# A change to a kernel

A Trainium2 kernel in Tile. Each change is traced through the code before it is run; then its result is given, and at the end why.

## The inputs

From the reference program:

~~~python
D_MODEL = 1024
BATCH = 1
SEQ = 256
DEPTH = 2
D_MIX = D_MODEL
D_CONV = D_MIX // 4
D_LRU = D_MIX // 4
D_ATTN = D_MIX // 2
CONV_KERNEL = 31
LRU_HEADS = 4
LRU_HEAD_DIM = D_LRU // LRU_HEADS
LRU_CONV = 4
LRU_C = 8.0
HEAD_DIM = 64
N_Q_HEADS = D_ATTN // HEAD_DIM
N_KV_HEADS = 2
GQA_REP = N_Q_HEADS // N_KV_HEADS
KV_DIM = N_KV_HEADS * HEAD_DIM
WINDOW = 128
BLOCK = 128
REL_BUCKETS = 32
REL_MAX_DIST = 128
D_FF = 2816
ALPHA = (2.0 * DEPTH) ** 0.25
BETA = (8.0 * DEPTH) ** -0.25
LN_EPS = 1e-5
D_IN = 2 * D_CONV + 2 * D_LRU + D_ATTN + 2 * KV_DIM
DEPTH_2 = 1
GRID_W = 64
CTX_LEN = 256
ATT_HEADS = 8
ATT_KV_HEADS = 2
ATT_GROUPS = ATT_HEADS // ATT_KV_HEADS
ATT_DIM = ATT_HEADS * HEAD_DIM
KV_DIM_2 = ATT_KV_HEADS * HEAD_DIM
ROPE_BASE = 10000.0
ATT_SCALE = HEAD_DIM ** -0.5
NEG_INF = -1e30
RWKV_HEADS = 8
RWKV_DIM = RWKV_HEADS * HEAD_DIM
DECAY_LORA = 64
ICL_LORA = 64
GATE_LORA = 128
GN_EPS = 64e-5
N_EXPERTS = 32
TOP_K = 4
D_EXPERT = D_MODEL
SWIGLU_LIMIT = 7.0
def setup_inputs(seed=0):
    out = dict(first_inputs(seed))
    for name, value in second_inputs(seed + 1).items():
        if name != "x":
            out[name + "_2"] = value
    return out
def setup_inputs(seed=0):
    import zlib
    import numpy as np
    out = dict(_drawn_inputs(seed))
    spreads = {}
    factors = {'conv_dw_b': 3.121,
     'conv_ln_b': 4.797,
     'lru_ba': 6.479,
     'lru_bx': 8.0,
     'attn_sinks': 8.0,
     'g_post_ffn_2': 4.015,
     'att_sinks_2': 8.0,
     'w2_f_2': 3.088,
     'ln_x_b_2': 3.653,
     'b_router_2': 2.857,
     'b_gate_up_2': 8.0,
     'b_down_2': 8.0}
    for name, (base, spread) in spreads.items():
        noise = np.random.default_rng([zlib.crc32(name.encode()), seed]).standard_normal(out[name].shape)
        drawn = base * np.exp(spread * noise) if base else spread * noise
        out[name] = jnp.asarray(drawn.astype(out[name].dtype))
    for name, factor in factors.items():
        out[name] = (out[name] * factor).astype(out[name].dtype)
    return out
~~~

## The kernel

This version passes the check below. Parts that the changes do not touch are left out, as marked.

~~~python
import math
from contextlib import ExitStack
import numpy as np
import concourse.bass as bass
import concourse.tile as tile
from concourse import mybir
from concourse._compat import with_exitstack
F32 = mybir.dt.float32
F32R = mybir.dt.float32r
I32 = mybir.dt.int32
AF = mybir.ActivationFunctionType
ALU = mybir.AluOpType
AX = mybir.AxisListType
PSUM = bass.MemoryType.PSUM
P = 128
# ... lines 16 to 18 left out
NB = DFF // 256
ALPHA = (2.0 * DEPTH) ** 0.25
LN_EPS = 1e-5
RMS_EPS = 1e-6
GN_EPS = 64e-5
CK = 31
NEG = -1e30
# ... lines 26 to 32 stand in the diff
C_GPRE, C_N = 103, 111
class Ctx:
    pass
def bc(ap, n, axis):
    s = list(ap.shape)
    idx = [slice(None)] * len(s)
    idx.insert(axis, None)
    s.insert(axis, n)
    return ap[tuple(idx)].to_broadcast(s)
@with_exitstack
def program(ctx: ExitStack, tc: tile.TileContext, a, out, dbg=None, upto=99, only=None):
    nc = tc.nc
    dbg = dbg or {}
    def tpool(**k):
        return tc.tile_pool(reuse_waits="tile", **k)
    V, S, G, T = nc.vector, nc.scalar, nc.gpsimd, nc.tensor
    def dump(name, ap):
# ... lines 50 to 57 stand in the diff
    ident = const("ident", [P, P], src=a["ident"])
    def mm3(o, lh, ll, rh, rl, start, stop):
        T.matmul(o, lh, rh, start=start, stop=False)
        T.matmul(o, lh, rl, start=False, stop=False)
        T.matmul(o, ll, rh, start=False, stop=stop)
    def rstd_of(pool, ssum, scale, eps, tag, n=1):
        v = pool.tile([P, n], F32, name=tag + "v", tag=tag + "v")
        G.tensor_scalar(v, ssum, scale, eps, op0=ALU.mult, op1=ALU.add)
        r = pool.tile([P, n], F32, name=tag + "r", tag=tag + "r")
        G.tensor_tensor(r, v, mhalf[:, :n], op=ALU.pow)
# ... lines 68 to 79 stand in the diff
            self.srcs, self.stg, self.hl, self.ahead = srcs, stg, hl, ahead
            self.n = 0
            self.t = {}
        def ensure(self, i):
            while self.n < min(i + 1, len(self.srcs)):
                src = self.srcs[self.n]
                w = src.shape[-1]
                f = self.stg.tile([P, 2048], F32, name="wst", tag="wst")
                nc.sync.dma_start(f[:, :w], src)
                h = self.hl.tile([P, 2048], F32R, name="wh", tag="wh")
                S.copy(h[:, :w], f[:, :w])
                l = self.hl.tile([P, 2048], F32R, name="wl", tag="wl")
                V.tensor_tensor(l[:, :w], f[:, :w], h[:, :w].bitcast(F32), op=ALU.subtract)
# ... lines 93 to 97 left out
    def second_consts(pool):
# ... lines 99 to 111 left out
        V.tensor_scalar(k.h, cc[:, C_W0:C_W0 + 16], 0.5, None, op0=ALU.mult)
        k.ka = pool.tile([P, 2, 4], F32, name="kah")
        V.tensor_scalar(k.ka[:, 0], cc[:, C_KA:C_KA + 4], 0.5, None, op0=ALU.mult)
        V.tensor_scalar(k.ka[:, 1], k.ka[:, 0], -1.0, 1.0, op0=ALU.mult, op1=ALU.add)
        k.mu0 = pool.tile([P, 15], F32, name="mu0")
        V.tensor_tensor(k.mu0, cc[:, C_MP:C_MP + 15], cc[:, C_MN:C_MN + 15], op=ALU.add)
        V.tensor_scalar(k.mu0, k.mu0, -1.0, 1.0, op0=ALU.mult, op1=ALU.add)
        return k
    def normed_T(pool, pst, xt, mod, dst_h, dst_l):
# ... lines 121 to 129 left out
        for c in range(8):
            ps = pst.tile([P, 512], F32, name="tp", tag="tp")
            for t in range(2):
                T.transpose(ps[:, t * P:(t + 1) * P], xs[t][:, c * P:(c + 1) * P], ident)
            f = pool.tile([P, 256], F32, name="hch", tag="hch", bufs=2)
            V.tensor_scalar(f, ps[:, :256], modc[:, mod, 0, c:c + 1], modc[:, mod, 1, c:c + 1],
                            op0=ALU.mult, op1=ALU.add)
            S.copy(dst_h[:, c], f)
            V.tensor_tensor(dst_l[:, c], f, dst_h[:, c].bitcast(F32), op=ALU.subtract)
# ... lines 139 to 145 left out
    def proj_tok(ps, w, t, hh, hl_, n=256, off=0):
# ... lines 147 to 151 left out
    def shifted(pool, k2, ps, ch, dst):
# ... lines 153 to 155 left out
        S.activation(z[:, 1:257], ps, AF.Identity, bias=cc[:, C_BIN + ch:C_BIN + ch + 1])
        V.tensor_scalar(dst, z[:, 1:257], k2.mu0[:, ch:ch + 1], None, op0=ALU.mult)
        V.scalar_tensor_tensor(dst, z[:, 0:256], cc[:, C_MP + ch:C_MP + ch + 1], dst, op0=ALU.mult, op1=ALU.add)
        V.scalar_tensor_tensor(dst, z[:, 2:258], cc[:, C_MN + ch:C_MN + ch + 1], dst, op0=ALU.mult, op1=ALU.add)
    CH = dict(wl=0, al=1, k=2, v=6, r=10, gl=14)
    def wkv(pool, psb, pst, k2, f, s_in, s_out, yT):
# ... lines 162 to 165 left out
        V.tensor_tensor(kkr, f.kT, bc(cc[:, C_KK:C_KK + 4], 256, 2), op=ALU.mult)
# ... lines 167 to 174 left out
        S.activation(rn, rn, AF.Exp, scale=-0.5)
        kkn = pool.tile([P, 4, 256], F32, name="kkn")
        V.tensor_tensor(kkn, kkr, rn, op=ALU.mult)
        AR, BKT, M, kd = [], [], [], []
        PC = pool.tile([P, 2, 4, 4], F32, name="PC")
        for d in range(2):
# ... lines 181 to 232 left out
            for p in range(4):
                for h in range(2):
                    hs = slice(64 * h, 64 * h + 64)
# ... lines 236 to 317 left out
        for k in range(4):
            cs = (k, 3 - k)
# ... lines 320 to 344 left out
            for d in range(2):
                for p in range(4):
                    for h in range(2):
                        hs = slice(64 * h, 64 * h + 64)
                        T.matmul(ps[hs, d, p], BK[d][:, cs[d], p, hs], UV[d][:, cs[d], P * p + 64 * h:P * p + 64 * h + 64],
                                 start=True, stop=True)
            if k < 3 or s_out is not None:
                sn = s_out if k == 3 else sts[k % 2]
                for h in range(2):
                    hs = slice(64 * h, 64 * h + 64)
                    src = ps[hs]
                    if st is not None:
                        src = pool.tile([P, 2, 4, 64], F32, name="sa", tag="e0")[hs]
# ... lines 358 to 360 left out
            if yT is not None:
                py = psb.tile([P, 2, 4, 64], F32, name="wb", tag="wb")
                for d in range(2):
                    for p in range(4):
                        T.matmul(py[:, d, p], st[:, d, p].rearrange("q h i -> q (h i)"), AR[d][:, 4 * p + cs[d], 1],
                                 start=d == p == 0, stop=False, skip_group_check=True)
                        for h in range(2):
                            hs = slice(64 * h, 64 * h + 64)
# ... lines 369 to 485 left out
    def block1():
        KF, KM = 0.25 / ALPHA, 1.0 / ALPHA
        EPS = LN_EPS / (ALPHA * ALPHA)
        with ExitStack() as p1:
# ... lines 490 to 493 left out
            pgu = p1.enter_context(tpool(name="p1g", bufs=2, space=PSUM))
# ... lines 495 to 564 left out
            def ffn_ht(t):
                st = state[t]
                pt = pst.tile([P, 4, P], F32, name="tp", tag="tp")
# ... lines 568 to 573 left out
            def ffn_down(l, ph, t, b):
                st = state[t]
                if b == 0:
                    st.acc = pac.tile([P, 2, 512], F32, name="acc", tag="acc")
# ... lines 578 to 594 left out
            def mixer_consts(l):
# ... lines 596 to 629 left out
                m.hs = per.tile([P, 2, 256], F32, name="hs", tag="hs")
# ... lines 631 to 652 left out
            def conv_in(l, t):
# ... lines 654 to 658 left out
                pt = pst.tile([P, 4, P], F32, name="tp", tag="tp")
# ... lines 660 to 670 left out
            def conv_out(l, t):
                m, st = mx, state[t]
                pt = pst.tile([P, 4, P], F32, name="tp", tag="tp")
# ... lines 674 to 682 left out
                pt = pst.tile([P, 4, P], F32, name="tp", tag="tp")
# ... lines 684 to 692 left out
            def kv_in(l, t):
# ... lines 694 to 698 left out
                pt = pst.tile([P, 4, P], F32, name="tp", tag="tp")
# ... lines 700 to 702 left out
            def lru(l, t):
# ... lines 704 to 707 left out
                pt = pst.tile([P, 4, P], F32, name="tp", tag="tp")
# ... lines 709 to 752 left out
            def attn(l, t):
# ... lines 754 to 757 left out
                pt = pst.tile([P, 4, P], F32, name="tp", tag="tp")
# ... lines 759 to 762 left out
                W = P * (t + 1)
# ... lines 764 to 780 left out
                po = pst.tile([P, 4, P], F32, name="tp", tag="tp")
# ... lines 782 to 795 left out
                st.yh = per.tile([P, 8, P], F32R, name="yh", tag=f"xh{t}")
                st.yl = per.tile([P, 8, P], F32R, name="yl", tag=f"xl{t}")
                split(st.yh[:, 4:8], st.yl[:, 4:8], po)
                split(st.yh[:, 2:4], st.yl[:, 2:4], st.av[:, 2])
            def wout(l, t, i):
                st = state[t]
                if i == 3:
                    st.acc = pac.tile([P, 2, 512], F32, name="acc", tag="acc")
# ... lines 804 to 842 left out
    def block2(hf):
        with ExitStack() as p2:
# ... lines 845 to 939 left out
            with ExitStack() as pw:
# ... lines 941 to 945 left out
                for t in range(2):
                    po = pst.tile([P, 4, P], F32, name="tp", tag="tp")
                    for c in range(4):
# ... lines 949 to 951 left out
                        ob = P - P * t
# ... lines 953 to 965 left out
                        for g in range(2):
# ... lines 967 to 971 left out
                            (S.copy if g else V.tensor_copy)(pT, pp)
                            for b in range(4):
                                T.matmul(po[64 * g:64 * g + 64, c], vall[:, b, 64 * g:64 * g + 64], pT[:, b],
                                         start=b == 0, stop=b == 3)
                    S.copy(ah[:, :, t * P:(t + 1) * P], po)
                    V.tensor_tensor(al_[:, :, t * P:(t + 1) * P], po, ah[:, :, t * P:(t + 1) * P].bitcast(F32), op=ALU.subtract)
                g2 = ap_.tile([P, 512], F32, name="g2")
                nc.scalar.dma_start(g2, a["g2"])
                S.activation(gl, gl, AF.Tanh, scale=0.5)
                V.tensor_scalar(gl, gl, 1.0, 0.5, op0=ALU.add, op1=ALU.mult)
                ynT = ap_.tile([P, 4, 256], F32, name="ynT")
                for t in range(2):
                    ps = pst.tile([P, 4, P], F32, name="tp", tag="tp")
                    for p in range(4):
                        T.transpose(ps[:, p], yT[:, p, t * P:(t + 1) * P], ident)
# ... lines 987 to 991 left out
                    V.tensor_tensor(yc, pv, bc(st_[:, 0], 64, 2), op=ALU.subtract)
# ... lines 993 to 996 left out
                    V.tensor_tensor(yc, yc, bc(r, 64, 2), op=ALU.mult)
                    ps = pst.tile([P, 4, P], F32, name="tp", tag="tp")
                    ycf = yc.rearrange("q h i -> q (h i)")
                    for p in range(4):
                        T.transpose(ps[:, p], ycf[:, p * P:(p + 1) * P], ident)
                    for p in range(4):
                        V.tensor_scalar(ynT[:, p, t * P:(t + 1) * P], ps[:, p], cc[:, C_LW + p:C_LW + p + 1],
                                        cc[:, C_LB + p:C_LB + p + 1], op0=ALU.mult, op1=ALU.add)
                for p in range(4):
# ... lines 1006 to 1012 left out
                    S.copy(rh[:, p], o)
                    V.tensor_tensor(rl[:, p], o, rh[:, p].bitcast(F32), op=ALU.subtract)
            dump("atT", ah.bitcast(F32))
            dump("rwT", rh.bitcast(F32))
            with ExitStack() as pw:
                mp = pw.enter_context(tpool(name="p2m", bufs=1))
                stg = pw.enter_context(tpool(name="p2n", bufs=1))
                hlp = pw.enter_context(tpool(name="p2o", bufs=2))
# ... lines 1021 to 1023 left out
                for j in range(8):
                    ps = psb.tile([P, 2, 256], F32, name="wb", tag="wb")
                    h, l = stream.get(j // 2)
                    for i, (yh, yl) in enumerate(((ah, al_), (rh, rl))):
                        for k in range(4):
                            o = 256 * (4 * i + k) + P * (j % 2)
                            T.matmul(ps[:, i], h[:, o:o + P], yh[:, k], start=k == 0, stop=False)
                            T.matmul(ps[:, i], h[:, o:o + P], yl[:, k], start=False, stop=False)
                            T.matmul(ps[:, i], l[:, o:o + P], yh[:, k], start=False, stop=k == 3)
# ... lines 1033 to 1036 left out
                    S.copy(mh[:, j], m0[:, 0])
                    V.tensor_tensor(ml[:, j], m0[:, 0], mh[:, j].bitcast(F32), op=ALU.subtract)
                rows = mp.tile([P, 3, D], F32, name="rows")
                make_rows(mp, pst, "tp", [rows[:, i] for i in range(3)], range(3))
                acc = [[psb.tile([P, 512], F32, name="wb", tag="wb") for h in range(2)] for t in range(2)]
                for i in range(4):
                    h, l = stream.get(4 + i)
                    for t in range(2):
                        for c in range(2):
                            k = 2 * i + c
                            for hf_ in range(2):
                                o = 1024 * c + 512 * hf_
                                mm3(acc[t][hf_], mh[:, k, t * P:(t + 1) * P], ml[:, k, t * P:(t + 1) * P],
                                    h[:, o:o + 512], l[:, o:o + 512], k == 0, k == 7)
                for t in range(2):
                    ss = mp.tile([P, 2], F32, name="mss", tag="mss", bufs=2)
                    junk = mp.tile([P, 512], F32, name="junk", tag="junk", bufs=2)
                    for h in range(2):
                        S.activation(junk, acc[t][h], AF.Square, accum_out=ss[:, h:h + 1])
                    V.tensor_tensor(ss[:, 0:1], ss[:, 0:1], ss[:, 1:2], op=ALU.add)
                    r = rstd_of(mp, ss[:, 0:1], 1.0 / D, 4 * RMS_EPS, f"mr{t}")
                    for h in range(2):
                        s_ = slice(512 * h, 512 * h + 512)
                        V.scalar_tensor_tensor(hf[t][:, s_], acc[t][h], r, rows[:, 2, s_], op0=ALU.mult, op1=ALU.mult)
# ... lines 1061 to 1065 left out
                    V.scalar_tensor_tensor(hf[t], xf[t], r, rows[:, 1], op0=ALU.mult, op1=ALU.mult)
                    V.tensor_tensor(hf[t], hf[t], rows[:, 0], op=ALU.add)
                    dump(f"hf{t}", hf[t])
    def experts(hf, pool, wp):
        with ExitStack() as p3:
            px = ExitStack()
            pp = px.enter_context(tpool(name="p3p", bufs=1))
# ... lines 1073 to 1079 stand in the diff
            wr = pp.tile([P, 8, NE], F32, name="wr")
            nc.scalar.dma_start(wr, a["wrouter"])
            br = pp.tile([P, NE], F32, name="br")
            nc.scalar.dma_start(br, a["brouter"].to_broadcast([P, NE]))
            bgu = pp.tile([64, 2, 512], F32, name="bgu")
            nc.scalar.dma_start(bgu, a["bgu"])
            bgh = pool.tile([64, 2, 512], F32R, name="bgh")
            S.copy(bgh, bgu)
            bgl = pool.tile([64, 2, 512], F32R, name="bgl")
            V.tensor_tensor(bgl, bgu, bgh.bitcast(F32), op=ALU.subtract)
# ... lines 1090 to 1093 left out
            for t in range(2):
                hT = pp.tile([P, 8, P], F32, name="hfT", tag="hfT")
                for q in range(2):
                    ps = pms.tile([P, 4, P], F32, name="ms", tag="ms")
                    for c in range(4):
                        T.transpose(ps[:, c], hf[t][:, (4 * q + c) * P:(4 * q + c + 1) * P], ident)
                    (V.tensor_copy if q else S.copy)(hT[:, 4 * q:4 * q + 4], ps)
                ps = pms.tile([P, 512], F32, name="ms", tag="ms")
                for k in range(8):
                    T.matmul(ps[:, :NE], hT[:, k], wr[:, k], start=k == 0, stop=k == 7)
                lg = pp.tile([P, NE], F32, name="lg", tag="lg", bufs=2)
                V.tensor_tensor(lg, ps[:, :NE], br, op=ALU.add)
                mx = pp.tile([P, 8], F32, name="mx8", tag="mx8", bufs=2)
                V.max(mx, lg)
                s_ = pp.tile([P, NE], F32, name=f"sel{t}")
                ab = pp.tile([P, 1], F32, name="nab", tag="nab", bufs=2)
                eq = pp.tile([P, 2, NE], F32, name="eqs", tag="eqs", bufs=2)
# ... lines 1111 to 1113 left out
                V.tensor_scalar(eq[:, 0], lg, mx[:, 3:4], None, op0=ALU.is_equal)
                V.tensor_tensor_scan(eq[:, 1], ones[:, :NE], eq[:, 0], 0.0, op0=ALU.mult, op1=ALU.add)
# ... lines 1116 to 1124 left out
                V.memset(gt, 0.0)
                V.tensor_scalar(gt[:, :NE], lg, sm, None, op0=ALU.mult)
                gates.append(gt)
                sel.append(s_)
            pos, gh = [], []
            for t in range(2):
                ps = pms.tile([P, 512], F32, name="ms", tag="ms")
# ... lines 1132 to 1141 stand in the diff
                gh.append(h_)
            ps = pms.tile([P, 512], F32, name="ms", tag="ms")
            for t in range(2):
                T.matmul(ps[:, :NE], tri[:, 1], sel[t], start=t == 0, stop=t == 1)
            cnt = pool.tile([P, NE], I32, name="cnt")
            V.tensor_copy(cnt, ps[:, :NE])
            acc = [[pac.tile([P, 512], F32, name=f"ac{t}{h}") for h in range(2)] for t in range(2)]
            for t in range(2):
                ps = pms.tile([P, 512], F32, name="ms", tag="ms")
                T.transpose(ps[:, :P], gates[t], ident)
                gT = pp.tile([P, P], F32, name="gTt", tag="gTt")
                V.tensor_copy(gT, ps[:, :P])
                for h in range(2):
                    T.matmul(acc[t][h], gT, bdn[:, 512 * h:512 * h + 512], start=True, stop=False, skip_group_check=True)
# ... lines 1156 to 1164 stand in the diff
                return ob
            def gather(xg, oh):
                n = xg.shape[2]
                for q in range(2):
                    ps = pms.tile([P, 4, n], F32, name="ms", tag="ms")
                    for c in range(4):
                        for t in range(2):
                            cc_ = (4 * q + c) * P
                            T.matmul(ps[:, c], hf[t][:, cc_:cc_ + P], oh[t], start=t == 0, stop=t == 1)
                    S.copy(xg[:, 4 * q:4 * q + 4], ps)
            def up(pl, xg, ob, W, r, bufs):
                ps = pgu.tile([P, 512], F32, name="eg", tag="eg")
                T.matmul(ps, ob.rearrange("p a s -> p (a s)"), bgh[:, r], start=True, stop=False, skip_group_check=True)
                T.matmul(ps, ob.rearrange("p a s -> p (a s)"), bgl[:, r], start=False, stop=False, skip_group_check=True)
                for k in range(8):
                    for j in range(2):
# ... lines 1181 to 1186 stand in the diff
                S.activation(th, gg, AF.Tanh, scale=0.5 * 1.702)
                uu = pl.tile([P, 256], F32, name="uu", tag="uu", bufs=bufs)
                V.tensor_scalar(uu, ps[:, 256:], 7.0, -7.0, op0=ALU.min, op1=ALU.max)
                V.scalar_tensor_tensor(gg, th, 1.0, gg, op0=ALU.add, op1=ALU.mult)
                V.scalar_tensor_tensor(gg, uu, 1.0, gg, op0=ALU.add, op1=ALU.mult)
                return gg
            def turn(hT, h, r):
                pt = pms.tile([P, 512], F32, name="ms", tag="ms")
                for j in range(2):
                    T.transpose(pt[:, j * P:(j + 1) * P], h[:, j * P:(j + 1) * P], ident)
                S.copy(hT[:, r], pt[:, :256].rearrange("p (j b s) -> p j b s", j=2, b=2))
            def down(hT, W, flip):
                ps = pgu.tile([P, 512], F32, name="eg", tag="eg")
                for k in range(8):
                    r, b, j = k // 4, (k // 2) % 2, k % 2
                    for c in range(2):
                        w = W[8 + 2 * (c ^ flip) + k // 4]
                        T.matmul(ps[64 * c:64 * c + 64], hT[:, r, j, b], w[:, 512 * (k % 4):512 * (k % 4) + 512],
                                 start=k == 0, stop=k == 7)
                return ps
            def prepare(q):
                if 2 * q >= NE:
                    return None
                x = Ctx()
                x.oh = [pool.tile([P, 3 * SLOTS], F32, name="oh", tag="oh", bufs=4) for t in range(2)]
                pick(x.oh, 2 * q, 0, slice(0, SLOTS))
                pick(x.oh, 2 * q, 0, slice(2 * SLOTS, 3 * SLOTS))
                pick(x.oh, 2 * q + 1, 0, slice(SLOTS, 2 * SLOTS))
                x.ob = [one(pool, 2 * q + i, 4) for i in range(2)]
                x.xg = pool.tile([P, 8, P], F32, name="xg", tag="xg", bufs=1)
                gather(x.xg, [o[:, :P] for o in x.oh])
                return x
            def slots(x, q):
                ps = pms.tile([P, 4, P], F32, name="ms", tag="ms")
                pg = pms.tile([P, 512], F32, name="ms", tag="ms")
                for v in range(2):
                    for t in range(2):
                        T.transpose(ps[:, 2 * v + t], x.oh[t][:, SLOTS * v:SLOTS * v + P], ident)
                    for t in range(2):
                        T.matmul(pg[:, 2 * v:2 * v + 2], x.oh[t][:, SLOTS * v:SLOTS * v + P], gh[t][:, 2 * q:2 * q + 2],
                                 start=t == 0, stop=t == 1)
                x.sT = pool.tile([P, 4, P], F32R, name="sT", tag="sT", bufs=1)
                V.tensor_copy(x.sT, ps)
                x.gs = pool.tile([P, 4], F32, name="gs", tag="gs", bufs=1)
                V.tensor_copy(x.gs, pg[:, :4])
                x.yh = pool.tile([P, 2, 512], F32R, name="eyh", tag="eyh", bufs=1)
                x.yl = pool.tile([P, 2, 512], F32R, name="eyl", tag="eyl", bufs=1)
            def put(x, ps, i):
                for h in range(2):
                    rs = slice(64 * (h ^ i), 64 * (h ^ i) + 64)
                    g = x.gs[rs, 2 * h + i:2 * h + i + 1]
                    S.activation(x.yh[rs, h], ps[rs], AF.Copy, scale=g)
                    V.scalar_tensor_tensor(x.yl[rs, h], ps[rs], g, x.yh[rs, h].bitcast(F32), op0=ALU.mult, op1=ALU.subtract)
            def scatter(x, last):
                for t in range(2):
                    for h in range(2):
# ... lines 1243 to 1248 stand in the diff
                xg = mpool.tile([P, 8, SLOTS], F32, name="xg", tag="xg")
                gather(xg, oh)
# ... lines 1251 to 1286 stand in the diff
                    i = len(Ws)
                    w = wp.tile([P, 2048], F32, name="ew", tag="ew")
                    nc.sync.dma_start(w, a["wexp"][i // 12, i % 12])
                    Ws[i] = w
            load(NWE)
            x, prev = prepare(0), None
            for e in range(NE):
                q, i = divmod(e, 2)
                W = [Ws.get(12 * e + j) for j in range(12)]
                xg = x.xg[:, :, SLOTS * i:SLOTS * i + SLOTS]
                h0 = up(pool, xg, x.ob[i], W, 0, 2)
                if i == 0 and prev is not None:
                    scatter(prev, False)
                h1 = up(pool, xg, x.ob[i], W, 1, 2)
                hT = pool.tile([P, 2, 2, 2, SLOTS], F32, name="eT", tag="eT", bufs=2)
                turn(hT, h0, 0)
                if i == 0:
                    slots(x, q)
                else:
# ... lines 1306 to 1316 stand in the diff
            scatter(prev, True)
            pm_.close()
            pool = p3.enter_context(tpool(name="p3q", bufs=1))
            grow = pool.tile([P, D], F32, name="gmoe")
            make_rows(pool, pms, "ms", [grow], [3])
            for t in range(2):
                ss = pool.tile([P, 2], F32, name="oss", tag="oss", bufs=2)
                o = pool.tile([P, D], F32, name="orow", tag="orow", bufs=2)
                for h in range(2):
                    S.activation(o[:, 512 * h:512 * h + 512], acc[t][h], AF.Square, accum_out=ss[:, h:h + 1])
                V.tensor_tensor(ss[:, 0:1], ss[:, 0:1], ss[:, 1:2], op=ALU.add)
                r = rstd_of(pool, ss[:, 0:1], 1.0 / D, RMS_EPS, f"or{t}")
                for h in range(2):
                    s_ = slice(512 * h, 512 * h + 512)
                    V.scalar_tensor_tensor(o[:, s_], acc[t][h], r, grow[:, s_], op0=ALU.mult, op1=ALU.mult)
                V.tensor_tensor(o, o, xf[t], op=ALU.add)
                nc.sync.dma_start(out[0, t * P:(t + 1) * P], o)
    with ExitStack() as p3:
        pool = p3.enter_context(tpool(name="p3", bufs=1))
        hf = [pool.tile([P, D], F32, name=f"hf{t}") for t in range(2)]
        if only == 3:
            for t in range(2):
                nc.sync.dma_start(hf[t], a["t_hf"][t])
                nc.sync.dma_start(xf[t], a["t_xf"][t])
            nc.sync.dma_start(mods, a["t_mods"])
        else:
            block2(hf)
# ... lines 1344 to 1350 stand in the diff
            experts(hf, ep, wp)
def perm_heads():
    return np.concatenate([np.arange(64) + 64 * (g * 4 + c) for c in range(4) for g in range(2)])
def rel_bucket():
    qi = np.arange(128)[:, None]
    kj = np.arange(256)[None, :]
    dist = np.maximum(qi - kj + 128, 0)
    large = 16 + (np.log(np.maximum(dist, 1).astype(np.float32) / np.float32(16)) / np.float32(math.log(128 / 16))
                  * np.float32(16)).astype(np.int32)
    return np.where(dist < 16, dist, np.minimum(large, 31)), (qi - kj + 128 >= 0) & (qi - kj + 128 < 128)
def cols(v):
    return np.ascontiguousarray(np.asarray(v).reshape(-1, 128).T)
def layout(i):
# ... lines 1364 to 1366 left out
    o["ident"] = np.eye(128, dtype=f)
    o["x"] = i["x"][0]
    gu = np.stack([i["ffn_w_gate"], i["ffn_w_up"]], 3).reshape(DEPTH, 2, 2, 4, 128, 2, NB, 256)
    o["wgu"] = np.ascontiguousarray(gu.transpose(0, 1, 6, 2, 4, 3, 5, 7)).reshape(DEPTH, 2, NB, 2, 128, 2048)
    wd = i["ffn_w_down"].reshape(DEPTH, 2, NB, 2, 128, 1024)
    o["wd"] = np.ascontiguousarray(wd.transpose(0, 1, 2, 4, 3, 5)).reshape(DEPTH, 2, NB, 128, 2048)
    ph = perm_heads()
    w = i["w_in"][:, :, np.concatenate([np.arange(1024), 1024 + ph, np.arange(1536, 1792)])]
    o["win"] = np.ascontiguousarray(w[:, :, :1536].reshape(DEPTH, 2, 4, 128, 3, 512).transpose(0, 4, 1, 3, 2, 5)).reshape(DEPTH, 6, 128, 2048)
    o["win6"] = np.ascontiguousarray(w[:, :, 1536:].reshape(DEPTH, 8, 128, 256).transpose(0, 2, 1, 3)).reshape(DEPTH, 128, 2048)
    w = i["w_out"][:, np.concatenate([np.arange(512), 512 + ph])].reshape(DEPTH, 4, 2, 128, 1024)[:, ::-1]
    o["wout"] = np.ascontiguousarray(w.transpose(0, 1, 3, 2, 4)).reshape(DEPTH, 4, 128, 2048)
# ... lines 1379 to 1383 left out
    assert mc.shape[1] == MC_N
    o["mc"] = np.ascontiguousarray(mc.reshape(DEPTH, MC_N, 2, 128).transpose(0, 3, 2, 1))
    lw = np.zeros((DEPTH, 128, 2, 2, 128), f)
    for g in range(2):
        for j in range(2):
            s_ = slice(64 * j, 64 * j + 64)
# ... lines 1390 to 1395 left out
    o["abias"] = np.ascontiguousarray(np.where(valid[:, None, :], i["rel_bias"][bucket][:, :, hp].transpose(0, 2, 1), f(NEG)))
    o["ctx"] = i["ctx_2"][0]
    cT = np.zeros((128, 8, 32), f)
    cT[:, :, 0] = cols(i["c_2"][0])
    cT[:, :, 1] = cols(i["c_ctx_2"])
    o["cT"] = cT
    w = i["w_ada_2"][0].reshape(8, 128, 3, 2048)
    o["wada"] = np.ascontiguousarray(w.transpose(2, 0, 1, 3))
    b = i["b_ada_2"][0].reshape(3, 4, 512)
    o["bada"] = np.ascontiguousarray(np.repeat(b.transpose(1, 0, 2), 32, axis=0))
# ... lines 1406 to 1409 left out
    o["grow"] = np.stack([i["g_pre_ffn_2"][0], i["g_post_mix_2"][0], i["g_post_ffn_2"][0]])
    ph = perm_heads()
    att, rw, gt = np.arange(768), 768 + np.arange(1920), 2688 + np.arange(2048)
# ... lines 1413 to 1416 left out
    o["win2"] = np.ascontiguousarray(w.transpose(2, 1, 0, 3)).reshape(19, 128, 2048)
    b_in = i["b_in_2"][0]
    shift_order = np.concatenate([np.arange(1536, 1792), np.arange(512, 1536), np.arange(0, 512), np.arange(1792, 1920)])
# ... lines 1420 to 1423 left out
    o["cc"] = np.ascontiguousarray(np.concatenate([cols(v) for v in vec], axis=1))
    assert o["cc"].shape[1] == C_N
# ... lines 1426 to 1431 left out
    o["bones"] = np.kron(np.eye(2, dtype=f), np.ones((64, 64), f))
    s, t = np.arange(128)[:, None] % 64, np.arange(64)[None, :]
    o["cmask"] = np.stack([np.stack([s < t, s <= t], 1), np.stack([s > t, s >= t], 1)], 1).astype(f)
    row = np.repeat(np.arange(4, dtype=f), 64)
    col = np.tile(np.arange(64, dtype=f), 4)
    inv = (f(10000.0) ** (-np.arange(0, 32, 2, dtype=f) / f(32))).astype(f)
    tab = np.zeros((2, 256, 2, 2, 16), f)
    for r, x in enumerate((row, col)):
        ang = (x[:, None] * inv[None, :]).astype(f)
        tab[0, :, r] = np.cos(ang)[:, None]
        tab[1, :, r, 0] = -np.sin(ang)
        tab[1, :, r, 1] = np.sin(ang)
    o["rope"] = np.ascontiguousarray(tab.reshape(2, 2, 128, 64).transpose(2, 1, 0, 3))
    q, k = np.arange(128)[:, None], np.arange(128)[None, :]
    o["amask"] = np.stack([np.where(k <= q, 0, NEG), np.where(k >= q, 0, NEG)], 1).astype(f)
    o["sinks2"] = i["att_sinks_2"][:, hp]
    o["g2"] = i["g2_2"][0]
# ... lines 1449 to 1455 stand in the diff
    b = i["b_gate_up_2"][0].reshape(NE, 2, 2, 256, 2).transpose(2, 0, 1, 4, 3)
    o["bgu"] = np.ascontiguousarray(b).reshape(64, 2, 512)
    b = np.zeros((128, D), f)
    b[:NE] = i["b_down_2"][0]
    o["bdn"] = b
    we = np.empty((NE, 12, 128, 4, 512), f)
    gu = i["w_gate_up_2"][0].reshape(NE, 2, 4, 128, 4, 256, 2)
    we[:, :8] = gu.transpose(0, 4, 1, 3, 2, 6, 5).reshape(NE, 8, 128, 4, 512)
    we[:, 8:] = i["w_down_2"][0].reshape(NE, 2, 4, 128, 2, 512).transpose(0, 4, 1, 3, 2, 5).reshape(NE, 4, 128, 4, 512)
    o["wexp"] = we.reshape(NE, 12, 128, 2048)
    return o
def kernel(**inputs):
# ... lines 1468 to 1471 left out
    aps = {k: nc.dram_tensor(f"in_{k}", v.shape, mybir.dt.from_np(v.dtype), kind="ExternalInput").ap() for k, v in arrays.items()}
# ... lines 1473 to 1477 left out
~~~

## The check

Each version is built for the chip and then run in the instruction-level simulator with its race detector on. The run must end, and the outputs must be finite and agree with the reference within bounds. A version can fail by a data race, a semaphore race, a deadlock, NaN or inf, wrong values, a read of memory that it has not written, or a refusal by the build. The simulator fills memory that was never written with NaN and refuses most reads of bytes that still belong to an earlier tile. Tile gives a tile its slot at its first write; tiles of one tag take their slots in the order in which the code first writes them, while other ready work may be reordered; a deadlock over slots is found when the kernel is built.

## Change 1, to the kernel above

~~~diff
--- before.py
+++ after.py
@@ -26,7 +26,8 @@
 KAP = -0.5 * math.exp(-0.5)
 NE = 32
 SLOTS = 64
-NWE = 14
+BASE = (0, 64, 96, 160, 224)
+NWE = 15
 MC_CW, MC_CB, MC_G, MC_B, MC_LW, MC_LB, MC_BA, MC_BX, MC_LAM, MC_N = 0, 31, 32, 33, 34, 38, 39, 40, 41, 42
 C_BIN, C_MP, C_MN = 0, 37, 52
 C_W0, C_A0, C_KK, C_KA, C_RK, C_LW, C_LB = 67, 75, 83, 87, 91, 95, 99
@@ -50,8 +51,10 @@
         if name in dbg:
             nc.sync.dma_start(dbg[name], ap)
     consts = ctx.enter_context(tpool(name="consts", bufs=1))
-    def const(name, shape, dt=F32, src=None):
-        t = consts.tile(shape, dt, name=name)
+    early = ExitStack()
+    consts2 = early.enter_context(tpool(name="consts2", bufs=1, side="right"))
+    def const(name, shape, dt=F32, src=None, pool=None):
+        t = (pool or consts).tile(shape, dt, name=name)
         if src is not None:
             nc.sync.dma_start(t, src)
         return t
@@ -68,12 +71,12 @@
         return r
     mhalf = const("mhalf", [P, 8])
     V.memset(mhalf, -0.5)
-    modc = const("modc", [P, 3, 8, 8])
+    modc = const("modc", [P, 3, 8, 8], pool=consts2)
     mods = const("mods", [P, 3, 512])
-    S0 = const("S0", [P, 2, 4, 2, 64])
-    kctx = const("kctx", [P, 256])
-    vall = const("vall", [P, 4, P])
-    cc = const("cc", [P, C_N], src=a["cc"])
+    S0 = const("S0", [P, 2, 4, 2, 64], pool=consts2)
+    kctx = const("kctx", [P, 256], pool=consts2)
+    vall = const("vall", [P, 4, P], pool=consts2)
+    cc = const("cc", [P, C_N], src=a["cc"], pool=consts2)
     xf = [const(f"xf{t}", [P, D]) for t in range(2)]
     class Stream:
         def __init__(self, srcs, stg, hl, ahead):
@@ -1073,7 +1076,7 @@
             pac = p3.enter_context(tpool(name="p3a", bufs=1, space=PSUM))
             pgu = p3.enter_context(tpool(name="p3g", bufs=2, space=PSUM))
             pms = p3.enter_context(tpool(name="p3m", bufs=2, space=PSUM))
-            iota = pool.tile([P, P], F32, name="iota")
+            iota = pool.tile([P, 2, P], F32, name="iota")
             nc.scalar.dma_start(iota, a["iota"])
             tri = pp.tile([P, 2, P], F32, name="tri")
             nc.scalar.dma_start(tri, a["tri"])
@@ -1132,10 +1135,10 @@
                 T.matmul(ps[:, :NE], tri[:, 0], sel[t], start=True, stop=t == 0)
                 if t:
                     T.matmul(ps[:, :NE], tri[:, 1], sel[0], start=False, stop=True)
-                po = pool.tile([P, 4, NE], F32, name=f"pos{t}")
+                po = pool.tile([P, len(BASE), NE], F32, name=f"pos{t}")
                 V.scalar_tensor_tensor(po[:, 0], ps[:, :NE], 1.0, sel[t], op0=ALU.add, op1=ALU.mult)
-                for g in (3, 2, 1, 0):
-                    V.tensor_scalar(po[:, g], po[:, 0], -1.0 - SLOTS * g, None, op0=ALU.add)
+                for g in reversed(range(len(BASE))):
+                    V.tensor_scalar(po[:, g], po[:, 0], -1.0 - BASE[g], None, op0=ALU.add)
                 pos.append(po)
                 h_ = pool.tile([P, NE], F32, name=f"gh{t}")
                 V.tensor_scalar(h_, gates[t][:, :NE], 0.5, None, op0=ALU.mult)
@@ -1156,9 +1159,9 @@
             px.close()
             pm_ = ExitStack()
             mpool = pm_.enter_context(tpool(name="p3x", bufs=1))
-            def pick(o, e, g, cols):
+            def pick(o, e, g, cols, narrow=0):
                 for t in range(2):
-                    V.tensor_scalar(o[t][:, cols], iota[:, :o[t][:, cols].shape[1]], pos[t][:, g, e:e + 1], None, op0=ALU.is_equal)
+                    V.tensor_scalar(o[t][:, cols], iota[:, narrow, :o[t][:, cols].shape[1]], pos[t][:, g, e:e + 1], None, op0=ALU.is_equal)
             def one(pl, e, bufs):
                 ob = pl.tile([64, 2, SLOTS], F32R, name="ob", tag="ob", bufs=bufs)
                 V.tensor_copy(ob, bc(ident[0:64, e:e + 33:32], SLOTS, 2))
@@ -1181,6 +1184,8 @@
                         w = W[4 * r + 2 * j + k // 4]
                         T.matmul(ps[64 * j:64 * j + 64], xg[:, k], w[:, 512 * (k % 4):512 * (k % 4) + 512],
                                  start=False, stop=k == 7, skip_group_check=True)
+                return swiglu(pl, ps, bufs)
+            def swiglu(pl, ps, bufs):
                 gg = pl.tile([P, 256], F32, name="gg", tag="gg", bufs=2)
                 V.tensor_scalar(gg, ps[:, :256], 7.0, None, op0=ALU.min)
                 th = pl.tile([P, 256], F32, name="eth", tag="eth", bufs=bufs)
@@ -1243,6 +1248,52 @@
                         T.matmul(acc[t][h], x.sT[:, 2 * h + t], x.yh[:, h], start=False, stop=False, skip_group_check=True)
                         T.matmul(acc[t][h], x.sT[:, 2 * h + t], x.yl[:, h], start=False, stop=last, skip_group_check=True)
             hTo = mpool.tile([P, 3, 2, 2, 2, SLOTS], F32, name="hTo")
+            hTn = mpool.tile([P, 2, P], F32, name="hTn")
+            sTn = mpool.tile([P, 4, 2, P], F32R, name="sTn")
+            for c in range(4):
+                for t in range(2):
+                    V.tensor_scalar(sTn[:, c, t], iota[:, 0], -1.0, None, op0=ALU.is_equal)
+            def narrow_up(e, g, W):
+                oh = [mpool.tile([P, SLOTS], F32, name="oh", tag="oh", bufs=2) for t in range(2)]
+                pick(oh, e, g, slice(0, 32), 1)
+                xg = mpool.tile([P, 8, SLOTS], F32, name="xg", tag="xg")[:, :, :32]
+                gather(xg, [o[:, :32] for o in oh])
+                ob = mpool.tile([64, 2, 4, 32], F32R, name="obn", tag="obn")
+                for r in range(2):
+                    V.tensor_copy(ob[:, r, 2 * r:2 * r + 2], bc(ident[0:64, e:e + 33:32], 32, 2))
+                    V.tensor_copy(ob[:, r, 2 - 2 * r:4 - 2 * r], ident[0:64, 64:128].rearrange("p (j s) -> p j s", j=2))
+                ps = pgu.tile([P, 512], F32, name="eg", tag="eg")
+                for r in range(2):
+                    o_ = ob[:, r].rearrange("p a s -> p (a s)")
+                    T.matmul(ps, o_, bgh[:, r], start=r == 0, stop=False, skip_group_check=True)
+                    T.matmul(ps, o_, bgl[:, r], start=False, stop=False, skip_group_check=True)
+                for k in range(8):
+                    for b in range(4):
+                        T.matmul(ps[32 * b:32 * b + 32], xg[:, k], W[2 * b + k // 4][:, 512 * (k % 4):512 * (k % 4) + 512],
+                                 start=False, stop=k == 7, skip_group_check=True, tile_position=(0, 32 * b))
+                h = swiglu(mpool, ps, 1)
+                pt = pms.tile([P, 512], F32, name="ms", tag="ms")
+                for j in range(2):
+                    T.transpose(pt[:, j * P:(j + 1) * P], h[:, j * P:(j + 1) * P], ident)
+                S.copy(hTn, pt[:, :256].rearrange("p (j x) -> p j x", j=2))
+            def narrow_down(e, g, W):
+                ps, gs = slots_of(e, g, 1)
+                for c in range(4):
+                    cs = slice(32 * c, 32 * c + 32)
+                    V.tensor_copy(sTn[cs, c], ps[cs, :256].rearrange("p (t x) -> p t x", t=2))
+                ps = pgu.tile([P, 512], F32, name="eg", tag="eg")[:, :256]
+                for k in range(8):
+                    for c in range(4):
+                        o = 512 * (k % 4) + 256 * (c % 2)
+                        T.matmul(ps[32 * c:32 * c + 32], hTn[:, k % 2, 32 * (k // 2):32 * (k // 2) + 32],
+                                 W[8 + 2 * (c // 2) + k // 4][:, o:o + 256], start=k == 0, stop=k == 7,
+                                 tile_position=(0, 32 * c))
+                yh, yl = parts(ps, gs)
+                for t in range(2):
+                    for c in range(4):
+                        o = acc[t][c // 2][:, 256 * (c % 2):256 * (c % 2) + 256]
+                        for y in (yh, yl):
+                            T.matmul(o, sTn[:, c, t], y, start=False, stop=False, skip_group_check=True)
             def more_up(e, g, W):
                 oh = [mpool.tile([P, SLOTS], F32, name="oh", tag="oh", bufs=2) for t in range(2)]
                 pick(oh, e, g, slice(0, SLOTS))
@@ -1251,36 +1302,40 @@
                 ob = one(mpool, e, 1)
                 h = [up(mpool, xg, ob, W, r, 1) for r in range(2)]
                 for r in range(2):
-                    turn(hTo[:, g - 1], h[r], r)
-            def more_down(e, g, W):
+                    turn(hTo[:, g - 2], h[r], r)
+            def slots_of(e, g, narrow):
                 oh = [mpool.tile([P, P], F32, name="oh2", tag="oh2", bufs=2) for t in range(2)]
-                pick(oh, e, g, slice(0, P))
+                pick(oh, e, g, slice(0, P), narrow)
                 ps = pms.tile([P, 512], F32, name="ms", tag="ms")
                 for t in range(2):
                     T.transpose(ps[:, t * P:(t + 1) * P], oh[t], ident)
                 for t in range(2):
                     T.matmul(ps[:, 256:257], oh[t], gh[t][:, e:e + 1], start=t == 0, stop=t == 1)
+                gs = mpool.tile([P, 1], F32, name="gs", tag="gs")
+                V.tensor_copy(gs, ps[:, 256:257])
+                return ps, gs
+            def parts(ps, gs):
+                n = ps.shape[1]
+                yh = mpool.tile([P, 512], F32R, name="eyh", tag="eyh")[:, :n]
+                S.activation(yh, ps, AF.Copy, scale=gs)
+                yl = mpool.tile([P, 512], F32R, name="eyl", tag="eyl")[:, :n]
+                V.scalar_tensor_tensor(yl, ps, gs, yh.bitcast(F32), op0=ALU.mult, op1=ALU.subtract)
+                return yh, yl
+            def more_down(e, g, W):
+                ps, gs = slots_of(e, g, 0)
                 sT = mpool.tile([P, 2, P], F32R, name="sT", tag="sT")
                 V.tensor_copy(sT, ps[:, :256].rearrange("p (t x) -> p t x", t=2))
-                gs = mpool.tile([P, 1], F32, name="gs", tag="gs")
-                V.tensor_copy(gs, ps[:, 256:257])
-                ps = down(hTo[:, g - 1], W, 0)
-                yh = mpool.tile([P, 512], F32R, name="eyh", tag="eyh")
-                S.activation(yh, ps, AF.Copy, scale=gs)
-                yl = mpool.tile([P, 512], F32R, name="eyl", tag="eyl")
-                V.scalar_tensor_tensor(yl, ps, gs, yh.bitcast(F32), op0=ALU.mult, op1=ALU.subtract)
+                yh, yl = parts(down(hTo[:, g - 2], W, 0), gs)
                 for t in range(2):
                     for h in range(2):
                         hs = slice(64 * h, 64 * h + 64)
-                        T.matmul(acc[t][h], sT[hs, t], yh[hs], start=False, stop=False, skip_group_check=True)
-                        T.matmul(acc[t][h], sT[hs, t], yl[hs], start=False, stop=False, skip_group_check=True)
-            def further(n, f, e, W):
-                with tc.If(n > SLOTS):
-                    f(e, 1, W)
-                    with tc.If(n > 2 * SLOTS):
-                        f(e, 2, W)
-                        with tc.If(n > 3 * SLOTS):
-                            f(e, 3, W)
+                        for y in (yh, yl):
+                            T.matmul(acc[t][h], sT[hs, t], y[hs], start=False, stop=False, skip_group_check=True)
+            def further(n, narrow, f, e, W, g=1):
+                if g < len(BASE):
+                    with tc.If(n > BASE[g]):
+                        (narrow if g == 1 else f)(e, g, W)
+                        further(n, narrow, f, e, W, g + 1)
             Ws = {}
             def load(n):
                 while len(Ws) < min(n, 12 * NE):
@@ -1306,11 +1361,11 @@
                     nxt = prepare(q + 1)
                 turn(hT, h1, 1)
                 n = nc.values_load(cnt[0:1, e:e + 1], min_val=0, max_val=256)
-                further(n, more_up, e, W)
+                further(n, narrow_up, more_up, e, W)
                 load(12 * e + 8 + NWE)
                 W = [Ws.get(12 * e + j) for j in range(12)]
                 put(x, down(hT, W, i), i)
-                further(n, more_down, e, W)
+                further(n, narrow_down, more_down, e, W)
                 load(12 * e + 12 + NWE)
                 if i:
                     prev, x = x, nxt
@@ -1344,7 +1399,9 @@
         if upto < 3:
             for t in range(2):
                 nc.sync.dma_start(out[0, t * P:(t + 1) * P], hf[t])
+            early.close()
             return
+        early.close()
         with ExitStack() as pw:
             ep = pw.enter_context(tpool(name="p3e", bufs=1))
             wp = pw.enter_context(tpool(name="p3w", bufs=NWE))
@@ -1449,7 +1506,7 @@
     wu = np.concatenate([i["w_up_att_2"][0][ph], i["w_up_rwkv_2"][0]]).reshape(8, 128, 4, 256)
     o["wup"] = np.ascontiguousarray(wu.transpose(2, 1, 0, 3)).reshape(4, 128, 2048)
     o["wout2"] = np.ascontiguousarray(i["w_out_2"][0].reshape(4, 2, 128, 1024).transpose(0, 2, 1, 3)).reshape(4, 128, 2048)
-    o["iota"] = np.ascontiguousarray(np.broadcast_to(np.tile(np.arange(64, dtype=f), 2), (128, 128)))
+    o["iota"] = np.ascontiguousarray(np.broadcast_to(np.stack([np.arange(128) % 64, np.arange(128) % 32]).astype(f), (128, 2, 128)))
     o["tri"] = np.stack([q < k, np.ones((128, 128))], 1).astype(f)
     o["wrouter"] = np.ascontiguousarray(i["w_router_2"][0].reshape(8, 128, NE).transpose(1, 0, 2))
     o["brouter"] = i["b_router_2"]
~~~

### Trace

1. Hunks in order.
- `NWE` 14→15: one more [128,2048] fp32 slot in `wp`. `BASE` gives passes of 64, 32, 64, 64, 64 slots.
- New pool `consts2` (`side="right"`) takes `modc`, `S0`, `kctx`, `vall`, `cc`.
- `iota` becomes [P,2,P], `po` [P,5,NE], `pick` gains `narrow`.
- `swiglu` is split from `up`.
- New `mpool` tiles `hTn`, `sTn`, `obn`; `narrow_up` and `narrow_down` use PSUM tags `eg` and `ms` and the `acc` tiles, with 32-column tiles in `eg`.
- `more_up`/`more_down` index `hTo[g-2]`; `slots_of`, `parts` are factored out; the `gs` copy moves ahead of the `sT` copy.
- `further` recurses over `BASE`.
- `early.close()` comes before the experts' pools.
- Host `iota` holds %64 and %32.

2. SBUF per partition, in bytes. Added: `wp` 8192, `iota` 512, `pos` 2×128=256, `hTn` 1024, `sTn` 4096, `obn` 1024; total 15104. Freed: `modc` 768, `S0` 4096, `kctx` 1024, `vall` 2048, `cc` 444; total 8380. Net growth is about 6.7 KiB, of which `mpool`'s 6144 is live only after `px.close()`. `wp` alone is 122880. The other pool sizes are partly left out, so the total cannot be formed. A refusal for space stays possible, unproven.

3. Is a `consts2` tile read after `early.close()`? `modc` is read in `normed_T`, `cc` in `shifted`, `wkv` and `block2`, `vall` in `block2`; all precede the close. The printed `experts` reads `ident`, `mhalf`, `xf`, all in `consts`. `make_rows` is left out; `mods` stays in `consts`. `p3` is opened later than `consts2` and outlives it, but `consts2` is the only pool printed on the right side.

4. Slot coverage. `po[:, g] = po[:, 0] - 1 - BASE[g]`, g = 4,3,2,1,0, so the in-place g=0 comes last. Pass 0 takes positions 0..63; pass 1 values 0..31 are 64..95; pass 2 is 96..159; pass 3 160..223; pass 4 224..255. Unselected tokens give -1-BASE, never equal to an `iota` value. The gates `n > 64, 96, 160, 224` match. `hTo[:, g - 2]` for g = 2,3,4 is 0,1,2, inside size 3, and is read under the same condition that wrote it.

5. `sTn` initial write: `iota[:, 0] == -1.0` is false everywhere, so all eight [c,t] blocks become 0 in F32R. `narrow_down` rewrites only `sTn[cs, c]`, partitions 32c..32c+31, so the off-diagonal rows stay zero for every expert. Input and output both start at partition 32c: 0, 32, 64, 96.

6. `narrow_up`, gather. `pick` writes `oh[t][:, :32]` from `iota[:, 1, :32]` = 0..31, and only `o[:, :32]` is read. `gather` has n=32, PSUM [P,4,32], two matmuls per c closing before the next `start`. `S.copy` fills `xg[:, 0:4, :32]` and `xg[:, 4:8, :32]`; the matmuls read `xg[:, k]`, the same 32 columns. Columns 32..63 are never touched.

7. Bias. `bgu` row index is a·32+e, with (a, r) splitting the four 256-blocks. In `up`, partition half j uses `W[4*r + 2*j + k//4]`, block 2r+j, and bias row e+32j of `bgh[:, r]`. In the narrow form b=2r+j gives `W[2*b + k//4]` = 4r+2j+k//4, the same tile. For r=0, `ob[:, 0, 0:2]` is the one-hot and `ob[:, 0, 2:4]` is `ident[0:64, 64:128]`, all zero; for r=1 the one-hot is at 2:4 and zeros at 0:2. All of `ob` is written. Quadrant b therefore receives the bias of block b once.

8. Accumulation in `eg`. The first bias matmul has `start=True` over 128 partitions × 512 columns and sets every bit; three more bias matmuls add, then 32 matmuls with `start=False` add into quadrant b. `tile_position=(0, 32*b)` equals the operands' start partition 0 and the output's start 32b, as the Trainium skill, "TensorE: Matmul & The Clock Gate", requires; it also records a 4×4 packing measured, next to a remark that quadrant 3 of the bus table is unsupported. All use one row position, so the row-tile collision does not arise.

9. `hTn`. h is [(b,s), 256]; transpose j yields [feature, (b,s)], so `hTn[:, j, 32b+s]` holds features 256b+128j onward. In `narrow_down`, k has j=k%2, b=k//2: k=0 gives 0, k=3 gives 256+128=384, k=7 gives 768+128=896, each equal to 128k. `W[8 + 2*(c//2) + k//4]` picks output half c//2 and K-group k//4, offset 512(k%4)+256(c%2): k=7, c=3 reads `W[11][:, 1792:2048]`, in range. Quadrant c holds output columns 256c..256c+255.

10. Can the four interleaved `start=k == 0` groups in one bank clear each other? The Trainium skill, "PSUM — Partial Sum Buffer", says a first matmul clears bits only on the quadrants it writes, and groups in different quadrants of a bank are independent. Each writes exactly one quadrant. `down` interleaves two 64-partition groups by the same rule, also without `skip_group_check`.

11. `slots_of(e, 1, 1)`. `iota[:, 1]` is col%32, so `oh` repeats four times and `ps[32c+s, t·128+token]` is the selector. Column 256 gets the gate on all 128 partitions; its `start` clears bits but leaves the transposed data. The `gs` copy and four `sTn` copies are all VectorE reads of that bank, each ordered by Tile after the TensorE writes. The `ms` tile is released after them; `narrow_down` holds one `ms` and one `eg` tile, within `bufs=2`.

12. `parts` on `ps[:, :256]`: n=256, all 128 partitions written. `yh`, `yl` are written and read on [:, :256] only. ScalarE and VectorE both read the `eg` bank, but the `yl` instruction reads `yh` and so waits for the activation.

13. Scatter. `sTn[:, c, t]` is K=128 with only rows 32c.. nonzero, so `acc[t][c//2][:, 256(c%2):+256]` receives quadrant c of y; other rows are finite and multiply zero. Empty slots have gate 0. The bits of `acc` were set over 512 columns by the `bdn` matmul, so these add. Operands are F32R on both sides, full height.

14. Weights. At `narrow_up` for expert e, tiles 12e..12e+14 are loaded in 15 slots; it reads `W[0..7]`. `load(12e+8+15)` reuses slots of 12e..12e+7, whose readers are earlier in code. `narrow_down` reads `W[8..11]`, still live until `load(12e+27)`. `bufs=NWE` follows the constant.

15. Weighing. No printed line gives a race, an unwritten read or a wrong index. What remains is build-side: net SBUF growth with an unknown total, the right-side pool, and the 32-column tile at position 96. The riskiest new access is the K=128 read of `sTn[:, c, t]`, closed by the `is_equal` with `-1.0` that zeroes all eight blocks. A pass is expected; a refusal is the likeliest alternative.

Verdict before the run: it passes the check (chance of passing: 69 in 100).

### Result

The version passed the check.

## Why change 1 passed

A near version failed with a data race:

~~~text
PsumBankConflict: PSUM bank conflict (core 0): PE WRITE(ac00_12282) and the earlier PE WRITE(ac00_12282) both use PSUM bank 0, partitions 0-31, and nothing orders them: the earlier instruction is PE instruction #7644 and engine PE is only synchronized with PE instructions through #7639. PSUM collision: two Tensor Engine matmuls from different row tiles (stationary operands at SBUF partitions 0 and 32, tiling mode 32x128) write the same PSUM bank quadrant (partitions 0-127 and 0-127) without ordering. The PE array runs different row tiles of one tiling mode concurrently; on trn2 this is NRT error 1004 (PSUM_COLLISION) at 4 or more fp32 columns per matmul and silently wrong sums at 1-2 columns [cut]
~~~

From that version to this one (the hunks that bear on the fault; 2 others are left out):

~~~diff
--- before.py
+++ after.py
@@ -1250,4 +1250,8 @@
             hTo = mpool.tile([P, 3, 2, 2, 2, SLOTS], F32, name="hTo")
             hTn = mpool.tile([P, 2, P], F32, name="hTn")
+            sTn = mpool.tile([P, 4, 2, P], F32R, name="sTn")
+            for c in range(4):
+                for t in range(2):
+                    V.tensor_scalar(sTn[:, c, t], iota[:, 0], -1.0, None, op0=ALU.is_equal)
             def narrow_up(e, g, W):
                 oh = [mpool.tile([P, SLOTS], F32, name="oh", tag="oh", bufs=2) for t in range(2)]
@@ -1274,5 +1278,8 @@
                 S.copy(hTn, pt[:, :256].rearrange("p (j x) -> p j x", j=2))
             def narrow_down(e, g, W):
-                sT, gs = slots_of(e, g, 1)
+                ps, gs = slots_of(e, g, 1)
+                for c in range(4):
+                    cs = slice(32 * c, 32 * c + 32)
+                    V.tensor_copy(sTn[cs, c], ps[cs, :256].rearrange("p (t x) -> p t x", t=2))
                 ps = pgu.tile([P, 512], F32, name="eg", tag="eg")[:, :256]
                 for k in range(8):
@@ -1285,8 +1292,7 @@
                 for t in range(2):
                     for c in range(4):
-                        cs = slice(32 * c, 32 * c + 32)
                         o = acc[t][c // 2][:, 256 * (c % 2):256 * (c % 2) + 256]
                         for y in (yh, yl):
-                            T.matmul(o, sT[cs, t], y[cs], start=False, stop=False, skip_group_check=True, tile_position=(32 * c, 0))
+                            T.matmul(o, sTn[:, c, t], y, start=False, stop=False, skip_group_check=True)
             def more_up(e, g, W):
                 oh = [mpool.tile([P, SLOTS], F32, name="oh", tag="oh", bufs=2) for t in range(2)]
~~~

The place most open to a fault is the scatter in `narrow_down`. The four quarters of `yh`/`yl` lie on partitions 32c..32c+31, while each `acc[t][c // 2]` is one PSUM bank that c=0,1 (or c=2,3) both write, on all 128 partitions.

The near version contracted each quarter alone: `sT[cs, t], y[cs]` with `tile_position=(32 * c, 0)`. For c=0 and c=1 the stationary operands start at SBUF partitions 0 and 32, mode 32x128, and write columns 0..255 and 256..511 of `ac00`. The message names those partitions, that mode and that tile. The rule stands in the message and in the Trainium skill, "PSUM — Partial Sum Buffer": different row tiles of one tiling mode may run together and must not write one bank and quadrant unordered; on trn2 this is a collision.

This version issues `T.matmul(o, sTn[:, c, t], y, ...)` at K=128, a single row position. The selection moves into the data: `is_equal` with `-1.0` zeroes all eight blocks of `sTn`, and `sTn[cs, c]` rewrites only rows 32c..32c+31, so the other quarters multiply zero.

`more_down` keeps half-height operands `sT[hs, t]`, `y[hs]`; there h selects both the row half and `acc[t][h]`, so two row tiles never share a bank. Behaviour on a chip: not run.

The trace in hindsight. Step 13 decided it with step 5: the scatter reads `sTn[:, c, t]` at K=128, and the off-diagonal rows stay zero. Step 13 noted "full height" but never tied it to row-tile collisions in `acc`; that hazard was tested only for `eg`, in step 8, and not for `more_down`. One number in step 2 is off: 15104 − 8380 is 6724 bytes, about 6.6 KiB, not 6.7 KiB. Steps 2 and 3 rested on left-out lines (pool sizes, `make_rows`); step 7 read the bias rows from the host's printed `bgu` and the layout of `ob` from the diff. The pass settles the build doubts: SBUF space, the right-side pool, and acceptance of `tile_position` column 96. Column 96 on a chip: not run.

To carry over. When a change splits a matmul's contraction into partition slices (row tiles), list the PSUM bank and quadrants each slice writes; slices from different row tiles of one tiling mode must not write the same bank and quadrant unordered; an ordering between them, separate PSUM tiles, or one full-height matmul whose stationary operand is zeroed outside the wanted rows before its first read avoids the collision.
